# A change to a kernel

A Trainium2 kernel in raw Bass. Each change is traced through the code before it is run; then its result is given, and at the end why.

## The inputs

From the reference program:

~~~python
D_MODEL = 1024
BATCH = 1
SEQ = 1024
DEPTH = 1
FOX_HEADS = 8
FOX_HEAD_DIM = 64
FOX_WIDTH = FOX_HEADS * FOX_HEAD_DIM
Q_BLOCK = 128
RWKV_HEADS = 8
RWKV_HEAD_DIM = 64
RWKV_WIDTH = RWKV_HEADS * RWKV_HEAD_DIM
DECAY_LORA = 64
AAA_LORA = 64
GATE_LORA = 128
LN_X_EPS = 64e-5
N_BRANCHES = 2
SHIFT_WIDTH = 3 * RWKV_WIDTH + DECAY_LORA + AAA_LORA + GATE_LORA
IN_SPLITS = [FOX_WIDTH, 2 * FOX_WIDTH, 3 * FOX_WIDTH, 3 * FOX_WIDTH + FOX_HEADS,
             3 * FOX_WIDTH + FOX_HEADS + SHIFT_WIDTH]
D_IN = 3 * FOX_WIDTH + FOX_HEADS + SHIFT_WIDTH + N_BRANCHES * D_MODEL
RWKV_SPLITS = [RWKV_WIDTH, 2 * RWKV_WIDTH, 3 * RWKV_WIDTH, 3 * RWKV_WIDTH + DECAY_LORA,
               3 * RWKV_WIDTH + DECAY_LORA + AAA_LORA]
N_GROUPS = 4
EXPERTS_PER_GROUP = 8
N_EXPERTS = N_GROUPS * EXPERTS_PER_GROUP
TOP_K = 2
D_EXPERT = 512
MOE_BLOCK = 128
NORM_EPS = 1e-6
kernel_name = 'fox_rwkv7_hmoe_adaln_block'
~~~

The reference program's inputs, by name, type and shape:

~~~text
x: float32 [1, 1024, 1024]
c: float32 [1, 1024]
ada_w: float32 [1, 1024, 6144]
ada_b: float32 [1, 6144]
norm1_g: float32 [1, 1024]
w_in: float32 [1, 1024, 5384]
fox_forget_b: float32 [1, 8]
shift_mu: float32 [1, 1792]
rwkv_w0: float32 [1, 512]
rwkv_w2: float32 [1, 64, 512]
rwkv_a0: float32 [1, 512]
rwkv_a2: float32 [1, 64, 512]
rwkv_g2: float32 [1, 128, 512]
rwkv_k_k: float32 [1, 512]
rwkv_k_a: float32 [1, 512]
rwkv_r_k: float32 [1, 8, 64]
ln_x_g: float32 [1, 512]
ln_x_b: float32 [1, 512]
w_out_fox: float32 [1, 512, 1024]
w_out_rwkv: float32 [1, 512, 1024]
w_o: float32 [1, 1024, 1024]
norm2_g: float32 [1, 1024]
router_group_w: float32 [1, 1024, 4]
router_group_b: float32 [1, 4]
router_expert_w: float32 [1, 1024, 32]
router_expert_b: float32 [1, 32]
exp_w1: float32 [1, 32, 1024, 512]
exp_w3: float32 [1, 32, 1024, 512]
exp_w2: float32 [1, 32, 512, 1024]
final_g: float32 [1024]
~~~

## The kernel

This version passes the check below. Parts that the changes do not touch are left out, as marked.

~~~python
from contextlib import ExitStack
import numpy as np
import concourse.bass as bass
from concourse import mybir
F32 = mybir.dt.float32
F32R = mybir.dt.float32r
I32 = mybir.dt.int32
ALU = mybir.AluOpType
ACT = mybir.ActivationFunctionType
AX = mybir.AxisListType
P = 128
D = 1024
S = 1024
TT = S // P
KT = D // P
H = 8
HD = 64
W = H * HD
NC5 = 512
LORA = 64
GLORA = 128
SHIFT = 3 * W + 2 * LORA + GLORA
COL_V = 2 * W
COL_F = 3 * W
COL_R = COL_F + H
COL_G = COL_R + SHIFT
CHUNK = 64
G, EPG = 4, 8
E = G * EPG
FE = 512
NEG = -1.0e30
EPS = 1e-6
LN_EPS = 64e-5
EXPM05 = float(np.exp(-0.5))
# ... lines 35 to 41 stand in the diff
    POOL = 100
    def __init__(self, nc, ctx):
        self.nc = nc
        self.pool = [ctx.enter_context(nc.semaphore(f"stage_{i}")) for i in range(self.POOL)]
        self.lasting = {n: ctx.enter_context(nc.semaphore(n)) for n in LASTING + SOFTWARE_DMA}
        self.names = {}
    def __call__(self, name):
        if name in self.lasting:
            return self.lasting[name]
        return self.pool[self.names.setdefault(name, len(self.names))]
    def next_stage(self, stage):
        used = [self.pool[i].num for i in range(len(self.names))]
        self.names = {}
        assert used == list(range(used[0], used[0] + len(used)))
        with self.nc.Block(f"{stage}_cleared") as block:
            @block.gpsimd
            def _(pool):
                pool.sem_clear(range(used[0], used[0] + len(used)))
class Ring:
    def __init__(self, sig, ring, ins):
        self.sig, self.ring = sig, ring
        ada = ins["ada_w"][0].rearrange("(p k) n -> p k n", k=KT)
        w_in = ins["w_in"][0].rearrange("(k p) n -> p k n", p=P)
        mod = [("mod", j, ada[:, :, j * NC5:(j + 1) * NC5]) for j in range(12)]
        self.proj = [(("q", "k")[j], 0, w_in[:, :, j * NC5:(j + 1) * NC5]) for j in range(2)]
        self.proj += [("v", 0, w_in[:, :, COL_V:COL_V + NC5])]
        self.proj += [("rwkv", j, w_in[:, :, COL_R + j * NC5:COL_R + min((j + 1) * NC5, SHIFT)]) for j in range(-(-SHIFT // NC5))]
        self.proj += [("gate", j, w_in[:, :, COL_G + j * NC5:COL_G + (j + 1) * NC5]) for j in range(2 * D // NC5)]
        self.order = mod[:4]
        for i, c in enumerate(self.proj):
            self.order += [c] + mod[4 + i:5 + i] if i < 8 else [c]
        self.turn = {(kind, j): i for i, (kind, j, _) in enumerate(self.order)}
    def load(self, sp, turns):
        for i in turns:
            src = self.order[i][2]
            if i >= 2:
                sp.wait_ge(self.sig("ring_used"), i - 1)
            sp.dma_start(self.ring[:, i % 2, :, 0:src.shape[2]], src).then_inc(self.sig(f"chunk_in{i % 2}"), 16)
    def arrived(self, eng, i):
        eng.wait_ge(self.sig(f"chunk_in{i % 2}"), 16 * (i // 2 + 1))
    def accumulate(self, nc, dve, link, j, c_silu, dst):
        i = self.turn["mod", j]
        self.arrived(dve, i)
        link(nc.vector.tensor_scalar(dst, self.ring[:, i % 2, 0, :], c_silu[:, 0:1], None, ALU.mult))
        for k in range(1, KT):
            last = nc.vector.scalar_tensor_tensor(out=dst, in0=self.ring[:, i % 2, k, :], scalar=c_silu[:, k:k + 1],
                                                  in1=dst, op0=ALU.mult, op1=ALU.add)
            if k < KT - 1:
                link(last)
        last.then_inc(self.sig("ring_used"), 1)
        dve.wait_ge(self.sig("ring_used"), i + 1)
# ... lines 93 to 99 left out
def modulate(nc, sig, bank, const, keep, ins, dram, weights):
    h_hi, h_lo, c_silu = keep["h_hi"], keep["h_lo"], keep["c_silu"]
    HALF = TT // 2
    with ExitStack() as ctx:
        sb = lambda name, shape, dt=F32: ctx.enter_context(nc.sbuf_tensor(name, shape, dt))
        x_in = sb("x_in", [P, TT, D])
        acc = sb("mod_acc", [P, 2, D])
        full = sb("h_full", [P, 2, NC5])
        sq = sb("x_sq", [P, D])
# ... lines 109 to 113 left out
        zero = sb("zero_row", [1, SHIFT])
        block = ctx.enter_context(nc.Block("modulate"))
# ... lines 116 to 124 left out
        def _(pool):
            pool.dma_start(g1_col[:], ins["norm1_g"][0].rearrange("(k p) -> p k", p=P), allow_slow_non_contiguous=True).then_inc(sig("g1_in"), 16)
            pool.dma_start(b_col[:], ins["ada_b"][0, 0:2 * D].rearrange("(k p) -> p k", p=P), allow_slow_non_contiguous=True).then_inc(sig("adab_in"), 16)
# ... lines 128 to 135 left out
        def _(dve):
# ... lines 137 to 140 left out
            for t in range(TT):
                dve.wait_ge(sig("x_ss"), t + 1)
                ts(ss[:, t:t + 1], ss[:, t:t + 1], 1.0 / D, EPS, ALU.mult, ALU.add).then_inc(sig("x_ms"), 1)
# ... lines 144 to 202 left out
def project(nc, sig, bank, const, keep, ins, dram, weights):
    h_hi, h_lo, c_silu, mod_bc, ring = (keep[n] for n in ("h_hi", "h_lo", "c_silu", "mod_bc", "ring"))
    proj = weights.proj
    with ExitStack() as ctx:
        sb = lambda name, shape, dt=F32: ctx.enter_context(nc.sbuf_tensor(name, shape, dt))
# ... lines 208 to 217 left out
        block = ctx.enter_context(nc.Block("project"))
# ... lines 219 to 229 left out
        def _(dve):
            link = Link(dve, sig("dve_link_p"))
            tt, stt, ts = nc.vector.tensor_tensor, nc.vector.scalar_tensor_tensor, nc.vector.tensor_scalar
            def split(j):
# ... lines 234 to 236 left out
                tt(w_lo[:, j % 2, :, 0:n], ring[:, i % 2, :, 0:n], w_hi[:, j % 2, :, 0:n].bitcast(F32), ALU.subtract).then_inc(sig("ring_used"), 1)
# ... lines 238 to 339 left out
        def _(pe):
# ... lines 341 to 345 left out
            for j, (kind, num, src) in enumerate(proj):
                n = src.shape[2]
                pe.wait_ge(sig("ring_used"), weights.turn[kind, num] + 1)
# ... lines 349 to 363 left out
            pe.wait_ge(sig("ring_used"), len(weights.order))
# ... lines 365 to 369 left out
def attend(nc, sig, bank, const, keep, ins, dram, ready):
    psum = const["psum"]
    items = [(h, t) for h in range(H) for t in range(TT)]
    with ExitStack() as ctx:
        sb = lambda name, shape, dt=F32: ctx.enter_context(nc.sbuf_tensor(name, shape, dt))
# ... lines 375 to 386 left out
        block = ctx.enter_context(nc.Block("attend"))
# ... lines 388 to 390 left out
        def _(sp):
# ... lines 392 to 394 left out
            for h in range(H):
# ... lines 396 to 408 left out
                if h == 1:
                    load_recur(sp, sig, ready, ins, dram)
# ... lines 411 to 417 left out
        def _(pool):
# ... lines 419 to 423 left out
            prepare_recur(nc, pool, sig, ready, ins)
# ... lines 425 to 468 left out
                act.wait_ge(sig("flipped"), n + 1)
                if n >= 2:
                    act.wait_ge(sig("mixed"), n - 1)
                nc.scalar.activation(probs_t[:, n % 2, 0:cols], psum[:, 4 * NC5:4 * NC5 + cols], ACT.Copy).then_inc(sig("probs_t"), 1)
            for n, (h, t) in enumerate(items):
                act.wait_ge(sig("neg_max"), n + 1)
                if n >= 3:
                    act.wait_ge(sig("flipped"), n - 2)
                cols = (t + 1) * P
                nc.scalar.activation(probs[:, n % 3, 0:cols], logits[:, n % 2, 0:cols], ACT.Exp,
                                     bias=neg_max[:, n:n + 1], accum_out=row_sum[:, n:n + 1]).then_inc(sig("probs"), 1)
                if n >= 1:
                    evacuate(n - 1)
            evacuate(len(items) - 1)
        @block.vector
        def _(dve):
            def scale(n):
                dve.wait_ge(sig("probs"), n + 1)
                nc.vector.reciprocal(row_sum[:, n:n + 1], row_sum[:, n:n + 1]).then_inc(sig("row_scale"), 1)
                dve.wait_ge(sig("row_scale"), n + 1)
                if n >= 2:
                    dve.wait_ge(sig("flipped"), n - 1)
                nc.vector.tensor_scalar(diag[:, n % 2, :], const["ident"][:], row_sum[:, n:n + 1], None, ALU.mult).then_inc(sig("diag"), 1)
            def finish(m):
                h, half = m // 2, m % 2
                dve.wait_ge(sig("mixed"), TT * h + 4 * (half + 1))
                if h >= 2 and half == 0:
                    dve.wait_ge(sig(f"o_t_out{h % 2}"), 16 * (h // 2))
                nc.vector.tensor_copy(o_t[:, h % 2, half * NC5:(half + 1) * NC5], bank[6 + half][0:HD, :]).then_inc(sig("o_t"), 1)
            dve.wait_ge(sig("att_const"), 2)
            for n, (h, t) in enumerate(items):
                cols = (t + 1) * P
                lg = logits[:, n % 2, :]
                dve.wait_ge(sig("scores_full"), n + 1)
                if t == 0:
                    head_here(dve, h)
                if n >= 2:
                    dve.wait_ge(sig("probs"), n - 1)
                nc.vector.scalar_tensor_tensor(out=lg[:, 0:cols], in0=scores(n)[:, 0:cols], scalar=HD ** -0.5,
                                               in1=gate_bias[:, h % 2, 0:cols], op0=ALU.mult, op1=ALU.add).then_inc(sig("scores_read"), 1)
                dve.wait_ge(sig("scores_read"), n + 1)
                nc.vector.tensor_tensor(lg[:, t * P:cols], lg[:, t * P:cols], causal[:], ALU.add).then_inc(sig("masked"), 1)
                dve.wait_ge(sig("masked"), n + 1)
                nc.vector.tensor_reduce(neg_max[:, n:n + 1], lg[:, 0:cols], AX.X, ALU.max, negate=True).then_inc(sig("neg_max"), 1)
                if n >= 1:
                    scale(n - 1)
                if n >= 6 and n % 4 == 2:
                    finish(n // 4 - 1)
# ... lines 517 to 530 stand in the diff
        "off_t": sb("off_t", [P, 6, P]),
        "v_m": sb("v_m", [P, 2, 2, W]),
        "fm_bk": sb("fm_bk", [P, H, 2, P]),
        "sa": sb("sa", [P, 2, W]),
        "state": sb("state", [P, 2, H // 2, P]),
    }
def load_recur(sp, sig, ready, ins, dram):
    sp.dma_start(ready["cur"][:, 0, :], dram["p_rwkv"][1:1 + P, :]).then_inc(sig("cur_in"), 16)
    sp.dma_start(ready["prev"][:], dram["p_rwkv"][0:P, :]).then_inc(sig("prev_in"), 16)
    for i, n in enumerate(RECUR_ROWS):
        src = ins[n] if n != "rwkv_r_k" else ins[n].rearrange("l h d -> l (h d)")
        sp.dma_start(ready["rows"][:, i, :], src.partition_broadcast(P).rearrange("p a n -> p (a n)")).then_inc(sig("rows_in"), 16)
    sp.dma_start(ready["lora_w"][0:LORA, 0, :], ins["rwkv_w2"][0]).then_inc(sig("rows_in"), 16)
    sp.dma_start(ready["lora_w"][LORA:2 * LORA, 1, :], ins["rwkv_a2"][0]).then_inc(sig("rows_in"), 16)
    sp.dma_start(ready["gate_w"][:], ins["rwkv_g2"][0]).then_inc(sig("rows_in"), 16)
def prepare_recur(nc, pool, sig, ready, ins):
    link = Link(pool, sig("pool_link_a"))
    tri, off_t, in_chunk, lora_w = (ready[n] for n in ("tri", "off_t", "in_chunk", "lora_w"))
    def select(ap, pattern, cm, base, op):
        link(nc.gpsimd.affine_select(out=ap, in_=ap, compare_op=op, fill=0.0, base=base,
                                     pattern=pattern, channel_multiplier=cm))
    pool.dma_start(ready["mu_bc"][:], ins["shift_mu"].partition_broadcast(P).rearrange("p a n -> p (a n)")).then_inc(sig("mu_in"), 16)
    link(nc.gpsimd.memset(lora_w[LORA:2 * LORA, 0, :], 0.0))
    link(nc.gpsimd.memset(lora_w[0:LORA, 1, :], 0.0))
    for m in (tri, off_t, in_chunk):
        link(nc.gpsimd.memset(m[:], 1.0))
    for n in ("v_m", "fm_bk", "sa", "state"):
        link(nc.gpsimd.memset(ready[n][:], 0.0))
    select(in_chunk[:], [[-CHUNK, 2]], 1, 0, ALU.is_ge)
    select(in_chunk[:], [[CHUNK, 2]], -1, CHUNK - 1, ALU.is_ge)
    for i in range(2):
        m = tri[:, i, :].rearrange("p (c t) -> p c t", c=2)
        select(m, [[-CHUNK, 2], [0, CHUNK]], 1, 0, ALU.is_ge)
        select(m, [[CHUNK, 2], [0, CHUNK]], -1, CHUNK - 1, ALU.is_ge)
        select(m, [[CHUNK, 2], [1, CHUNK]], -1, 0, ALU.is_ge if i else ALU.is_gt)
    for i in range(6):
        n = 1 << i
        m = off_t[:, i, :].rearrange("p (b u v) -> p b u v", u=2, v=n)
        select(m, [[0, P // (2 * n)], [1, 2], [0, n]], 0, -1, ALU.is_ge)
        select(m, [[-2 * n, P // (2 * n)], [0, 2], [0, n]], 1, 0, ALU.is_ge)
        select(m, [[2 * n, P // (2 * n)], [0, 2], [0, n]], -1, n - 1, ALU.is_ge)
    pool.wait_ge(sig("mu_in"), 16)
    pool.wait_ge(sig("cur_in"), 16)
    pool.wait_ge(sig("prev_in"), 16)
    token_shift(nc, link, ready["cur"][:, 0, :], ready["prev"], ready["mu_bc"])
    pool.wait_ge(sig("rows_in"), 16 * (len(RECUR_ROWS) + 3))
def token_shift(nc, link, cur, prev, mu_bc):
# ... lines 578 to 584 stand in the diff
    with ExitStack() as ctx:
        sb = lambda name, shape: ctx.enter_context(nc.sbuf_tensor(name, shape, F32))
        cur, prev, mu_bc, rows, lora_w, gate_w, in_chunk, tri, off_t = (
            ready[n] for n in ("cur", "prev", "mu_bc", "rows", "lora_w", "gate_w", "in_chunk", "tri", "off_t"))
        v_m, fm_bk, sa, state = (ready[n] for n in ("v_m", "fm_bk", "sa", "state"))
        w0, a0, k_k, k_a, r_k, ln_g, ln_b = (rows[:, i, :] for i in range(len(RECUR_ROWS)))
        lora = sb("lora", [P, 2 * P])
        lora_t = sb("lora_t", [P, 2 * P])
        gate = sb("rw_gate", [P, 2, W])
        sw = sb("sw", [P, W])
        aa = sb("aa", [P, W])
        p_in = sb("p_in", [P, W])
        p_inv = sb("p_inv", [P, W])
        p_ex = sb("p_ex", [P, W])
        p_end = sb("p_end", [P, 3, PAIRS, 2])
        kk = sb("kk", [P, W])
        kp = sb("kp", [P, W])
        tmp = sb("rw_tmp", [P, W])
        norm_k = sb("norm_k", [P, H])
        norm_y = sb("norm_y", [P, H])
        bonus = sb("bonus", [P, H])
        bonus_v = sb("bonus_v", [P, 3, W])
        tm = sb("tm", [P, 2, 4, W])
        fm_ar = sb("fm_ar", [P, 2, PAIRS, 2, P])
        gram_a = sb("gram_a", [P, H, 2, P])
        gram_r = sb("gram_r", [P, 2, H, 2, P])
        inv = sb("inv", [P, H, P])
        inv_t = sb("inv_t", [P, 2, H, P])
        a_off = sb("a_off", [P, 2, H, P])
        grow = sb("grow", [P, H, P])
        xv = keep["mod_bc"][:, 4, :].rearrange("p (b n) -> p b n", b=2)
        w_t = sb("w_t", [P, PAIRS, P])
        y = sb("rw_y", [P, 2, W])
        block = ctx.enter_context(nc.Block("recur"))
        def heads(ap, n=HD):
            return ap.rearrange("p (h d) -> p h d", d=n)
        def head(h):
            return slice(h * HD, (h + 1) * HD)
        def pair(j):
            return slice(j * P, (j + 1) * P)
        def tokens(ch):
            return slice(ch * CHUNK, (ch + 1) * CHUNK)
        def at(t, *pieces):
            if 0 <= t < TT:
                for piece in pieces:
                    piece(t)
        @block.sync
        def _(sp):
            def load(t):
                if t >= 2:
                    sp.wait_ge(sig("tm"), 4 * (t - 1))
                    sp.wait_ge(sig("v_m"), t - 1)
                sp.dma_start(cur[:, t % 2, :], dram["p_rwkv"][1 + t * P:1 + (t + 1) * P, :]).then_inc(sig(f"cur_in{t % 2}"), 16)
                if t >= 2:
                    sp.wait_ge(sig("shifted"), t - 1)
                sp.dma_start(prev[:], dram["p_rwkv"][t * P:(t + 1) * P, :]).then_inc(sig("prev_in"), 16)
            def store(t):
                sp.wait_ge(sig("tile_done"), t + 1)
                sp.dma_start(dram["o_rwkv"][t * P:(t + 1) * P, :], y[:, t % 2, :]).then_inc(sig(f"o_out{t % 2}"), 16)
# ... lines 644 to 649 stand in the diff
        @block.gpsimd
        def _(pool):
            link = Link(pool, sig("pool_link_r"))
            def shift(t):
                pool.wait_ge(sig(f"cur_in{t % 2}"), 16 * ((t + 1) // 2))
                pool.wait_ge(sig("prev_in"), 16 * t)
                token_shift(nc, link, cur[:, t % 2, :], prev, mu_bc)
                nc.gpsimd.nop().then_inc(sig("shifted"), 1)
            def part_v(t):
                if t >= 1:
                    pool.wait_ge(sig("shifted"), t)
                if t >= 2:
                    pool.wait_ge(sig("y_sum"), t - 1)
                c = cur[:, t % 2, 2 * W:3 * W]
                link(nc.gpsimd.tensor_copy(v_m[tokens(0), t % 2, 0, :], c[tokens(0), :]))
                nc.gpsimd.tensor_copy(v_m[tokens(1), t % 2, 1, :], c[tokens(1), :]).then_inc(sig("v_m"), 1)
                pool.wait_ge(sig("v_m"), t + 1)
            def key_norm(t):
                pool.wait_ge(sig("kk_ss"), t + 1)
                nc.gpsimd.tensor_tensor(norm_k[:], norm_k[:], const["neghalf"][:], ALU.pow).then_inc(sig("kk_rn"), 1)
            def y_norm(t):
                pool.wait_ge(sig("y_var"), t + 1)
                nc.gpsimd.tensor_tensor(norm_y[:], norm_y[:], const["neghalf"][:], ALU.pow).then_inc(sig("y_rstd"), 1)
            def y_gate(t):
                yt = y[:, t % 2, :]
                pool.wait_ge(sig("y_scaled"), t + 1)
                link(nc.gpsimd.tensor_tensor(yt, yt, bonus_v[:, t % 3, :], ALU.add))
                pool.wait_ge(sig("gate"), t + 1)
                nc.gpsimd.tensor_tensor(yt, yt, gate[:, t % 2, :], ALU.mult).then_inc(sig("tile_done"), 1)
            def off(i):
                def piece(t):
                    n = LEVELS * t + i
                    for g in range(2):
                        if i == 0:
                            pool.wait_ge(sig("gram"), 2 * (H * t + 4 * (g + 1)))
                        if n >= 2:
                            pool.wait_ge(sig("grow_full"), 2 * (n - 2) + g + 1)
                        hs = slice(4 * g, 4 * g + 4)
                        nc.gpsimd.tensor_tensor(a_off[:, n % 2, hs], gram_a[:, hs, 0, :],
                                                off_t[:, i + 1, :].unsqueeze(1).to_broadcast([P, 4, P]), ALU.mult).then_inc(sig("a_off"), 1)
                return piece
            for t in range(-1, TT + 1):
                at(t, off(1))
                at(t + 1, key_norm)
                at(t, off(2), off(3), off(4))
                at(t + 2, shift)
                at(t - 1, y_norm)
# ... lines 697 to 700 left out
        def _(act):
            def copy(out, ps, name):
                nc.scalar.activation(out, ps, ACT.Copy).then_inc(sig(name), 1)
            def lora_in(t):
                c = cur[:, t % 2, :]
                if t >= 1:
                    act.wait_ge(sig("shifted"), t)
                nc.scalar.activation(lora[:, 0:LORA], c[:, 3 * W:3 * W + LORA], ACT.Tanh).then_inc(sig("lora"), 1)
                copy(lora[:, LORA:2 * LORA], c[:, 3 * W + LORA:3 * W + 2 * LORA], "lora")
                nc.scalar.activation(lora[:, P:2 * P], c[:, 3 * W + 2 * LORA:SHIFT], ACT.Tanh, scale=0.5).then_inc(sig("lora"), 1)
# ... lines 711 to 806 left out
        def _(pe):
# ... lines 808 to 816 left out
            def decay_logit(t):
# ... lines 818 to 820 left out
                mm(bank[5], lora_t[:, 0:P], lora_w[:, 0, :], start=True, stop=True).then_inc(sig("z_full"), 1)
            def rate_logit(t):
                mm(bank[4], lora_t[:, 0:P], lora_w[:, 1, :], start=True, stop=True).then_inc(sig("a_full"), 1)
# ... lines 824 to 834 left out
            def flip(j):
                def piece(t):
                    if j == 0:
                        pe.wait_ge(sig("tm"), 4 * (t + 1))
# ... lines 839 to 842 left out
                    for i in range(4):
                        last = nc.tensor.transpose(bank[4 + j % 2][:, i * P:(i + 1) * P], tm[:, t % 2, i, pair(j)], ident[:])
# ... lines 845 to 870 left out
            def keys_v(t):
                pe.wait_ge(sig("gram"), 2 * H * (t + 1))
                pe.wait_ge(sig("v_m"), t + 1)
                for ch in range(2):
                    for h in range(H):
                        last = mm(bank[5][tokens(ch), head(h)], gram_a[:, h, 1, tokens(ch)], v_m[:, t % 2, ch, head(h)],
# ... lines 877 to 916 left out
            def w_rows(t):
# ... lines 918 to 920 left out
                for h in range(H):
                    rows_h = slice(h % 2 * HD, (h % 2 + 1) * HD)
                    last = mm(bank[7][rows_h, pair(h // 2)], tm[:, t % 2, 0, head(h)], inv_t[:, t % 2, h, :], start=True, stop=True)
# ... lines 924 to 942 left out
            def advance(ch):
                def piece(t):
                    pe.wait_ge(sig("sa"), 2 * t + ch + 1)
                    for j in range(PAIRS):
                        mm(bank[7][:, pair(j)], tm[:, t % 2, 3, pair(j)], v_m[:, t % 2, ch, pair(j)], start=True, stop=False)
                        last = mm(bank[7][:, pair(j)], tm[:, t % 2, 2, pair(j)], sa[:, ch, pair(j)], start=False, stop=True)
                    last.then_inc(sig("state_full"), 1)
                return piece
            def out(ch):
                def piece(t):
                    tok = tokens(ch)
                    for h in range(H):
                        ps = bank[6][tok, head(h)]
                        mm(ps, gram_r[:, t % 2, h, 1, tok], v_m[:, t % 2, ch, head(h)], start=False, stop=False)
# ... lines 957 to 995 left out
        def _(dve):
# ... lines 997 to 1001 left out
            def rkv(t):
                return (cur[:, t % 2, i * W:(i + 1) * W] for i in range(3))
# ... lines 1004 to 1012 left out
            def bias(t):
                dve.wait_ge(sig("z_full"), t + 1)
                tt(sw[:], bank[5], w0, ALU.add).then_inc(sig("z_biased"), 1)
                dve.wait_ge(sig("a_full"), t + 1)
# ... lines 1017 to 1028 left out
            def key_vectors(t):
# ... lines 1030 to 1034 left out
                stt(out=tm[:, b, 0, :], in0=kk[:], scalar=-1.0, in1=p_ex[:], op0=ALU.mult, op1=ALU.mult).then_inc(sig("tm"), 1)
                tt(tm[:, b, 1, :], r, p_in[:], ALU.mult).then_inc(sig("tm"), 1)
                tt(tm[:, b, 2, :], aa[:], p_inv[:], ALU.mult).then_inc(sig("tm"), 1)
                tt(tm[:, b, 3, :], kp[:], p_inv[:], ALU.mult).then_inc(sig("tm"), 1)
# ... lines 1039 to 1068 left out
                    for g in range(2):
                        dve.wait_ge(sig("grow_full"), 2 * (LEVELS * t + i) + g + 1)
                        tt(grow[:, 4 * g:4 * g + 4], heads(bank[g], P), ident_h, ALU.add).then_inc(sig("grow"), 1)
                return piece
            def advance(ch):
                def piece(t):
                    n = 2 * t + ch
                    dve.wait_ge(sig("state_full"), n + 1)
                    nxt = state[:, 1 - ch]
                    halves = [(slice(h * HD, (h + 1) * HD), slice(h * HD, (h + 1) * HD)) for h in range(2)]
                    for ks, vs in halves:
                        last = tt(nxt[ks, :, vs], heads(bank[7], P)[ks, :, vs], state[ks, ch, :, vs], ALU.add)
                        if ks.start == 0:
                            link(last)
                    mark(last, "state_read", n + 1)
                    for ks, vs in halves:
                        last = tt(nxt[ks, :, vs], nxt[ks, :, vs], p_end[ks, t % 3, :, ch:ch + 1].to_broadcast([HD, PAIRS, HD]), ALU.mult)
                        if ks.start == 0:
                            link(last)
                    mark(last, "state", n + 1)
                return piece
            def y_moments(t):
                yt = y[:, t % 2, :]
                dve.wait_ge(sig("y_sum"), t + 1)
                link(nc.vector.tensor_reduce(norm_y[:], heads(yt), AX.X, ALU.add))
                link(ts(norm_y[:], norm_y[:], 1.0 / HD, None, ALU.mult))
                link(tt(heads(yt), heads(yt), norm_y[:].unsqueeze(2).to_broadcast([P, H, HD]), ALU.subtract))
                link(tt(tmp[:], yt, yt, ALU.mult))
                link(nc.vector.tensor_reduce(norm_y[:], heads(tmp[:]), AX.X, ALU.add))
                ts(norm_y[:], norm_y[:], 1.0 / HD, LN_EPS, ALU.mult, ALU.add).then_inc(sig("y_var"), 1)
            def y_finish(t):
                yt = y[:, t % 2, :]
                dve.wait_ge(sig("y_rstd"), t + 1)
                link(tt(heads(yt), heads(yt), norm_y[:].unsqueeze(2).to_broadcast([P, H, HD]), ALU.mult))
                link(tt(yt, yt, ln_g, ALU.mult))
                mark(tt(yt, yt, ln_b, ALU.add), "y_scaled", t + 1)
            for t in range(-1, TT + 1):
                at(t + 1, gate_half)
                at(t, grown(0))
                at(t + 1, unit_keys, bias)
                at(t, grown(1))
                at(t - 1, advance(0))
                at(t + 1, rates, bonuses, bonus_values)
                at(t, grown(2))
                at(t + 1, key_vectors)
                at(t - 1, advance(1))
                at(t, grown(3))
                at(t - 1, y_moments, y_finish)
# ... lines 1117 to 1126 stand in the diff
        outward(nc, sig, bank, const, keep, ins, dram, raw, mixed_t)
def load_rows(sp, sig, raw, first, src):
    src = src.rearrange("(k p) n -> p k n", p=P)
    for k in range(0, src.shape[1], 2):
        sp.dma_start(raw[:, first + k:first + k + 2, :], src[:, k:k + 2, :]).then_inc(sig(f"raw_in{(first + k) // 2}"), 16)
def blend(nc, sig, bank, const, ins, dram, raw, mixed_t):
    ident, psum = const["ident"], const["psum"]
    WK = W // P
    with ExitStack() as ctx:
        sb = lambda name, shape, dt=F32: ctx.enter_context(nc.sbuf_tensor(name, shape, dt))
        w_r = sb("bl_w_r", [P, 2, KT, D], F32R)
        gates = sb("bl_gates", [P, 2, 2 * D])
        o_in = sb("bl_o_in", [P, 2, 2, W])
        o_r = sb("bl_o_r", [P, 2, 2, 2, W], F32R)
        mixed = sb("bl_mixed", [P, 2, D])
        block = ctx.enter_context(nc.Block("blend"))
        @block.sync
        def _(sp):
            def load(t):
                b = t % 2
                rows = slice(t * P, (t + 1) * P)
                if t >= 2:
                    sp.wait_ge(sig("o_fox_lo"), t - 1)
                    sp.wait_ge(sig("o_flipped"), t - 1)
                sp.dma_start(o_in[:, b, 1, :], dram["o_rwkv"][rows, :]).then_inc(sig(f"o_rwkv_in{b}"), 16)
                sp.dma_start(o_in[:, b, 0, :].rearrange("p (k t) -> p k t", t=P),
                             dram["o_fox_t"][:, rows].rearrange("(k p) t -> p k t", p=P)).then_inc(sig(f"o_fox_in{b}"), 16)
            def load_gates(t):
# ... lines 1155 to 1163 stand in the diff
            sp.wait_ge(sig("w_lo"), KT)
            load_rows(sp, sig, raw, 0, ins["w_o"][0])
            load(2)
            for t in range(2, TT):
                if t + 1 < TT:
                    load(t + 1)
                load_gates(t)
            for c in range(KT // 2):
                sp.wait_ge(sig(f"raw_in{c}"), 32)
        @block.tensor
        def _(pe):
            def flip(t):
                pe.wait_ge(sig(f"o_rwkv_in{t % 2}"), 16 * (t // 2 + 1))
                if t >= 2:
                    pe.wait_ge(sig("o_rwkv_lo"), t - 1)
                for k in range(WK):
                    last = nc.tensor.transpose(bank[t % 2][:, k * P:(k + 1) * P], o_in[:, t % 2, 1, k * P:(k + 1) * P], ident[:])
                last.then_inc(sig("o_flipped"), 1)
            def branches(t):
                pe.wait_ge(sig("o_fox_lo"), t + 1)
                pe.wait_ge(sig("o_rwkv_lo"), t + 1)
                for half in range(2):
                    cols = slice(half * NC5, (half + 1) * NC5)
                    if t >= 1:
                        pe.wait_ge(sig("branches_read"), 2 * (t - 1) + half + 1)
                    for j in range(2):
                        if t == 0 and half == 0:
                            pe.wait_ge(sig("w_lo"), WK * (j + 1))
                        o = [o_r[:, t % 2, j, i, :] for i in range(2)]
                        last = matmul3(nc, bank[4 + 2 * half + j],
                                       [([o[i][:, k * P:(k + 1) * P] for i in range(2)], [w_r[:, i, j * WK + k, cols] for i in range(2)])
                                        for k in range(WK)])
                    last.then_inc(sig("branches_full"), 1)
            def turn(t):
                pe.wait_ge(sig("mixed"), 2 * (t + 1))
                if t >= 1:
                    pe.wait_ge(sig("mixed_t"), t)
                for k in range(KT):
                    last = nc.tensor.transpose(psum[:, 2 * NC5 + k * P:2 * NC5 + (k + 1) * P], mixed[:, t % 2, k * P:(k + 1) * P], ident[:])
                last.then_inc(sig("mixed_flipped"), 1)
            flip(0)
            for s in range(TT + 1):
                if s + 1 < TT:
                    flip(s + 1)
                if s < TT:
                    branches(s)
                if s >= 1:
                    turn(s - 1)
        @block.scalar
        def _(act):
# ... lines 1214 to 1223 left out
            def weights_high(ks):
                for k in ks:
                    if k % 2 == 0:
                        act.wait_ge(sig(f"raw_in{k // 2}"), 16)
                    copy(w_r[:, 0, k, :], raw[:, k, :], "w_hi")
            weights_high(range(WK))
            high(0)
            weights_high(range(WK, KT))
# ... lines 1232 to 1238 left out
        def _(dve):
# ... lines 1240 to 1246 left out
            def weights_low(ks):
                for k in ks:
                    dve.wait_ge(sig("w_hi"), k + 1)
                    tt(w_r[:, 1, k, :], raw[:, k, :], w_r[:, 0, k, :].bitcast(F32), ALU.subtract).then_inc(sig("w_lo"), 1)
            def gate(t):
                dve.wait_ge(sig(f"gates_in{t % 2}"), 16 * (t // 2 + 1))
                for half in range(2):
# ... lines 1254 to 1259 left out
                    g2 = g[:, D + half * NC5:D + (half + 1) * NC5]
# ... lines 1261 to 1264 left out
            weights_low(range(WK))
            low(0)
            weights_low(range(WK, KT))
# ... lines 1268 to 1271 left out
def outward(nc, sig, bank, const, keep, ins, dram, raw, mixed_t):
# ... lines 1273 to 1275 left out
    with ExitStack() as ctx:
        sb = lambda name, shape, dt=F32: ctx.enter_context(nc.sbuf_tensor(name, shape, dt))
        w_r = sb("ow_w_r", [P, 2, KT, D], F32R)
# ... lines 1279 to 1281 left out
        x_in = sb("ow_x", [P, 2, D])
        squares = sb("ow_squares", [P, D])
        x_mid = sb("ow_x_mid", [P, 2, D])
        h_mid = sb("ow_h_mid", [P, 2, D])
# ... lines 1286 to 1288 left out
        block = ctx.enter_context(nc.Block("outward"))
# ... lines 1290 to 1311 left out
        def w_o_banks(t):
            return psum[:, (t % 2) * D:(t % 2 + 1) * D]
# ... lines 1314 to 1357 left out
        def _(act):
# ... lines 1359 to 1365 left out
            for k in range(KT):
                copy(w_r[:, 0, k, :], raw[:, k, :], "w_hi")
# ... lines 1368 to 1382 left out
        def _(dve):
# ... lines 1384 to 1387 left out
            def residual(t):
# ... lines 1389 to 1399 left out
                ts(ms[:, t:t + 1], ms[:, t:t + 1], 1.0 / D, EPS, ALU.mult, ALU.add).then_inc(sig("ow_ms"), 1)
# ... lines 1401 to 1405 left out
            for k in range(KT):
                dve.wait_ge(sig("w_hi"), k + 1)
                tt(w_r[:, 1, k, :], raw[:, k, :], w_r[:, 0, k, :].bitcast(F32), ALU.subtract).then_inc(sig("w_lo"), 1)
# ... lines 1409 to 1417 left out
def route(nc, sig, bank, const, keep, ins, dram):
# ... lines 1419 to 1421 left out
    with ExitStack() as ctx:
        sb = lambda name, shape, dt=F32: ctx.enter_context(nc.sbuf_tensor(name, shape, dt))
        ones = sb("rt_ones", [P, P])
        before = sb("rt_before", [P, P])
# ... lines 1426 to 1461 left out
        block = ctx.enter_context(nc.Block("route"))
# ... lines 1463 to 1605 left out
def experts(nc, sig, bank, const, keep, ins, dram):
# ... lines 1607 to 1610 left out
    with ExitStack() as ctx:
        sb = lambda name, shape, dt=F32: ctx.enter_context(nc.sbuf_tensor(name, shape, dt))
        x_in = sb("ex_x", [P, 2, D])
        x_t = sb("ex_x_t", [P, 2, 2, KT, P], F32R)
        w_r = sb("ex_w_r", [P, RING, 2, D], F32R)
# ... lines 1616 to 1618 left out
        y = sb("ex_y", [P, 2, D])
        idx = sb("ex_idx", [P, 2, 2], I32)
        spare = sb("ex_spare", [P, 1])
        block = ctx.enter_context(nc.Block("experts"))
# ... lines 1623 to 1626 left out
        def slots(eng, slot):
            inner = eng.value_load(blocks[0:1, 0:1], min_val=E // 2 - 2, max_val=BLOCKS // 2 - 2)
# ... lines 1629 to 1631 left out
            with eng.Fori(1, inner + 1) as j:
                slot((1, j), (0, j), (0, j + 1))
                slot((0, j + 1), (1, j), (1, j + 1))
            slot((1, inner + 1), (0, inner + 1), None)
        @block.sync
        def _(sp):
            inner = sp.value_load(blocks[0:1, 0:1], min_val=E // 2 - 2, max_val=BLOCKS // 2 - 2)
            with sp.Fori(0, inner + 1) as i:
# ... lines 1640 to 1647 left out
        def _(pool):
# ... lines 1649 to 1666 left out
            inner = pool.value_load(blocks[0:1, 0:1], min_val=E // 2 - 2, max_val=BLOCKS // 2 - 2)
# ... lines 1668 to 1674 left out
            with pool.Fori(0, inner) as j:
# ... lines 1676 to 1679 left out
            store(1, inner)
            store(0, inner + 1)
            store(1, inner + 1)
            for q in range(2):
                pool.wait_ge(sig(f"y_out{q}"), 16 * (inner + 2))
# ... lines 1685 to 1737 left out
        def _(act):
            def copy(out, src):
                return nc.scalar.activation(out, src, ACT.Copy)
            def x_hi(par, pair):
                act.wait_ge(sig(f"x_flipped{par}"), pair + 1)
                copy(x_t[:, par, 0].rearrange("p k t -> p (k t)"), psum[:, 0:D]).then_inc(sig(f"x_hi{par}"), 1)
# ... lines 1744 to 1786 left out
        def _(dve):
            def low(out, whole, high):
                return nc.vector.tensor_tensor(out, whole, high.bitcast(F32), ALU.subtract)
            def x_lo(par, pair):
                dve.wait_ge(sig(f"x_hi{par}"), pair + 1)
                parts = [x_t[:, par, i].rearrange("p k t -> p (k t)") for i in range(2)]
                low(parts[1], psum[:, 0:D], parts[0]).then_inc(sig(f"x_lo{par}"), 1)
# ... lines 1794 to 1822 left out
def combine(nc, sig, bank, const, keep, ins, dram, out):
# ... lines 1824 to 1826 left out
    with ExitStack() as ctx:
        sb = lambda name, shape: ctx.enter_context(nc.sbuf_tensor(name, shape, F32))
        squares = sb("cb_squares", [P, D])
        ms = sb("cb_ms", [P, TT])
        block = ctx.enter_context(nc.Block("combine"))
# ... lines 1832 to 1864 left out
        def _(dve):
            tt, stt, ts = nc.vector.tensor_tensor, nc.vector.scalar_tensor_tensor, nc.vector.tensor_scalar
            for s in range(TT + 2):
# ... lines 1868 to 1881 left out
                    stt(out=x_in[:, t, :], in0=x_in[:, t, :], scalar=ms[:, t:t + 1], in1=mod_bc[:, 4, :], op0=ALU.mult, op1=ALU.mult).then_inc(sig("cb_out"), 1)
                if 1 <= s <= TT:
                    dve.wait_ge(sig("cb_ss"), s)
                    ts(ms[:, s - 1:s], ms[:, s - 1:s], 1.0 / D, EPS, ALU.mult, ALU.add).then_inc(sig("cb_ms"), 1)
def constants(nc, sig, const):
    with nc.Block("constants") as block:
        @block.gpsimd
        def _(pool):
            nc.gpsimd.memset(const["ident"][:], 0.0).then_inc(sig("const_set"), 1)
            nc.gpsimd.memset(const["ones"][:], 1.0).then_inc(sig("const_set"), 1)
            nc.gpsimd.memset(const["neghalf"][:], -0.5).then_inc(sig("const_set"), 1)
            pool.wait_ge(sig("const_set"), 1)
            nc.gpsimd.affine_select(out=const["ident"][:], in_=const["ident"][:], compare_op=ALU.not_equal, fill=1.0,
                                    base=0, pattern=[[-1, P]], channel_multiplier=1).then_inc(sig("const_set"), 1)
            pool.wait_ge(sig("const_set"), 4)
def build(nc, ins, out):
    dram = {
        "p_rwkv": nc.dram_tensor("p_rwkv", (S + 1, SHIFT), F32, kind="Internal").ap(),
        "qk": nc.dram_tensor("qk", (2, 2, W, S), F32, kind="Internal").ap(),
        "v": nc.dram_tensor("v", (S, W), F32, kind="Internal").ap(),
        "ncum": nc.dram_tensor("ncum", (H, S), F32, kind="Internal").ap(),
        "o_fox_t": nc.dram_tensor("o_fox_t", (W, S), F32, kind="Internal").ap(),
        "o_rwkv": nc.dram_tensor("o_rwkv", (S, W), F32, kind="Internal").ap(),
        "gates": nc.dram_tensor("gates", (S, 2 * D), F32, kind="Internal").ap(),
        "x_mid": nc.dram_tensor("x_mid", (S, D), F32, kind="Internal").ap(),
        "h_mid": nc.dram_tensor("h_mid", (S, D), F32, kind="Internal").ap(),
        "pair_rows": nc.dram_tensor("pair_rows", (2 * S, D), F32, kind="Internal").ap(),
    }
    with ExitStack() as ctx:
        sig = Signals(nc, ctx)
        psum = ctx.enter_context(nc.psum_tensor("psum", [P, 8 * NC5], F32))
        bank = [psum[:, i * NC5:(i + 1) * NC5] for i in range(8)]
        sb = lambda name, shape, dt=F32: ctx.enter_context(nc.sbuf_tensor(name, shape, dt))
        const = {"ident": sb("ident", [P, P]), "ones": sb("ones", [P, P]), "neghalf": sb("neghalf", [P, H]), "psum": psum}
        keep = {"mod_bc": sb("mod_bc", [P, 5, D])}
        keep["logits"] = keep["mod_bc"][:, 4, 0:TT * (G + E)].rearrange("p (t e) -> p t e", e=G + E)
        constants(nc, sig, const)
        sig.next_stage("constants")
        with ExitStack() as early:
            sbe = lambda name, shape, dt=F32: early.enter_context(nc.sbuf_tensor(name, shape, dt))
            keep["ring"] = sbe("w_ring", [P, 2, KT, NC5])
            keep["h_hi"] = sbe("h_hi", [P, KT, S], F32R)
            keep["h_lo"] = sbe("h_lo", [P, KT, S], F32R)
            keep["c_silu"] = sbe("c_silu", [P, KT])
            weights = Ring(sig, keep["ring"], ins)
            modulate(nc, sig, bank, const, keep, ins, dram, weights)
            sig.next_stage("modulate")
# ... lines 1929 to 1941 stand in the diff
            keep["pair_w"] = sbl("pair_w", [P, TT, 2])
            keep["blocks"] = sbl("blocks", [1, 1 + BLOCKS], I32)
            keep["row_token"] = sbl("row_token", [P, BLOCKS], I32)
            keep["row_pair"] = sbl("row_pair", [P, BLOCKS], I32)
            keep["w13"] = sbl("w13", [P, 2, KT, 2, FE])
            keep["w2"] = sbl("w2", [P, 2, FE // P, D])
            route(nc, sig, bank, const, keep, ins, dram)
            sig.next_stage("route")
            experts(nc, sig, bank, const, keep, ins, dram)
            sig.next_stage("experts")
            combine(nc, sig, bank, const, keep, ins, dram, out)
INPUTS = ["x", "c", "ada_w", "ada_b", "norm1_g", "w_in", "fox_forget_b", "shift_mu", "rwkv_w0", "rwkv_w2", "rwkv_a0",
          "rwkv_a2", "rwkv_g2", "rwkv_k_k", "rwkv_k_a", "rwkv_r_k", "ln_x_g", "ln_x_b", "w_out_fox", "w_out_rwkv",
          "w_o", "norm2_g", "router_group_w", "router_group_b", "router_expert_w", "router_expert_b", "exp_w1",
          "exp_w3", "exp_w2", "final_g"]
def kernel(**inputs):
    import numpy as _np
    import concourse.bacc as _bacc
    from concourse import mybir as _mybir
    from concourse.bass_utils import run_bass_kernel_spmd as _run
    nc = _bacc.Bacc("TRN2", target_bir_lowering=False, num_devices=1)
    arrays, aps = {}, {}
    for name in INPUTS:
        a = _np.ascontiguousarray(inputs[name])
        arrays[f"in_{name}"] = a
        aps[name] = nc.dram_tensor(f"in_{name}", a.shape, _mybir.dt.from_np(a.dtype), kind="ExternalInput").ap()
    out = nc.dram_tensor("out", (1, S, D), F32, kind="ExternalOutput").ap()
    build(nc, aps, out)
    r = _run(nc, [arrays], core_ids=[0])
    return r.results[0]["out"]
~~~

## The check

Each version is built for the chip and then run in the instruction-level simulator with its race detector on. The run must end, and the outputs must be finite and agree with the reference within bounds. A version can fail by a data race, a semaphore race, a deadlock, NaN or inf, wrong values, a read of memory that it has not written, or a refusal by the build. The simulator fills memory that was never written with NaN and refuses most reads of bytes that still belong to an earlier tile. The race detector takes semaphore waits and drains, with what follows from them, as order. Queue order serves between TensorE's matmuls and transposes, except in the row-tile case below; on another engine it does not order a compute instruction's write after an earlier compute instruction's read, whatever the distance. It also counts as data races, when nothing orders them, two engines on one PSUM bank and 32-partition quadrant, reads included; two matmuls from different row tiles of one tiling mode into one bank and quadrant; and two Pool instructions in which different Q7 cores both read or both write the same 16 partitions, the cores being counted from each operand's start partition. A wait on an engine's compute instruction covers its earlier compute instructions. Most reads of SBUF or PSUM bytes last written under another tensor's name are refused, padding included.

## Change 1, to the kernel above

~~~diff
--- before.py
+++ after.py
@@ -35,7 +35,8 @@
 OVERFLOW_BLOCKS = 2 * S // P
 BLOCKS = E + OVERFLOW_BLOCKS
 ROWS = BLOCKS * P
-LASTING = ("chunk_in0", "chunk_in1", "ring_used", "w13_in00", "w13_in01", "w13_in10", "w13_in11", "w2_in0", "w2_in1")
+LASTING = ("chunk_in0", "chunk_in1", "ring_used", "raw_in0", "raw_in1", "raw_in2", "raw_in3",
+           "w13_in00", "w13_in01", "w13_in10", "w13_in11", "w2_in0", "w2_in1")
 SOFTWARE_DMA = ("g1_in", "adab_in", "fb_in", "wf_in", "g2_in", "zrow_out", "mu_in", "x_mid_out0", "x_mid_out1",
                 "h_mid_out0", "h_mid_out1", "x_in_e0", "x_in_e1", "y_out0", "y_out1")
 class Signals:
@@ -517,14 +518,17 @@
             scale(len(items) - 1)
             finish(2 * H - 1)
 RECUR_ROWS = ["rwkv_w0", "rwkv_a0", "rwkv_k_k", "rwkv_k_a", "rwkv_r_k", "ln_x_g", "ln_x_b"]
-def recur_buffers(nc, ctx):
+def recur_buffers(nc, ctx, raw):
+    flat = raw[:].rearrange("p k n -> p (k n)")
+    ends = np.cumsum([0, 2 * SHIFT, SHIFT, SHIFT, 2 * W])
+    cur, prev, mu_bc, lora_w = (flat[:, int(a):int(b)] for a, b in zip(ends, ends[1:]))
     sb = lambda name, shape: ctx.enter_context(nc.sbuf_tensor(name, shape, F32))
     return {
-        "cur": sb("rw_cur", [P, 2, SHIFT]),
-        "prev": sb("rw_prev", [P, SHIFT]),
-        "mu_bc": sb("mu_bc", [P, SHIFT]),
+        "cur": cur.rearrange("p (b n) -> p b n", b=2),
+        "prev": prev,
+        "mu_bc": mu_bc,
+        "lora_w": lora_w.rearrange("p (a n) -> p a n", a=2),
         "rows": sb("rw_rows", [P, len(RECUR_ROWS), W]),
-        "lora_w": sb("lora_w", [P, 2, W]),
         "gate_w": sb("gate_w", [P, W]),
         "in_chunk": sb("in_chunk", [P, 2]),
         "tri": sb("tri", [P, 2, P]),
@@ -578,7 +582,7 @@
     link(nc.gpsimd.tensor_tensor(prev[:], prev[:], cur, ALU.subtract))
     link(nc.gpsimd.tensor_tensor(prev[:], prev[:], mu_bc[:], ALU.mult))
     link(nc.gpsimd.tensor_tensor(cur, cur, prev[:], ALU.add))
-def recur(nc, sig, bank, const, keep, ready, dram):
+def recur(nc, sig, bank, const, keep, ins, ready, raw, dram):
     ident = const["ident"]
     LEVELS = 5
     PAIRS = H // 2
@@ -644,6 +648,13 @@
             load(1)
             for t in range(TT + 1):
                 at(t + 2, load)
+                if t == TT:
+                    sp.wait_ge(sig("shifted"), TT - 1)
+                    sp.wait_ge(sig("tm"), 4 * TT)
+                    sp.wait_ge(sig("v_m"), TT)
+                    sp.wait_ge(sig("a_full"), TT)
+                    load_rows(sp, sig, raw, 0, ins["w_out_fox"][0])
+                    load_rows(sp, sig, raw, W // P, ins["w_out_rwkv"][0])
                 at(t - 1, store)
             for b in range(2):
                 sp.wait_ge(sig(f"o_out{b}"), 16 * TT // 2)
@@ -1117,10 +1128,9 @@
                 at(t + 1, masked(0, 1))
                 at(t, grown(4))
                 at(t + 1, masked(2, 3), first(0), masked(4, 5, 6, 7), first(1))
-def merge(nc, sig, bank, const, keep, ins, dram):
+def merge(nc, sig, bank, const, keep, ins, dram, raw):
     with ExitStack() as ctx:
         sb = lambda name, shape: ctx.enter_context(nc.sbuf_tensor(name, shape, F32))
-        raw = sb("mg_raw", [P, KT, D])
         mixed_t = sb("mg_mixed_t", [P, KT, S])
         blend(nc, sig, bank, const, ins, dram, raw, mixed_t)
         sig.next_stage("blend")
@@ -1155,9 +1165,7 @@
                 if t >= 2:
                     sp.wait_ge(sig("mixed"), 2 * (t - 1))
                 sp.dma_start(gates[:, t % 2, :], dram["gates"][t * P:(t + 1) * P, :]).then_inc(sig(f"gates_in{t % 2}"), 16)
-            load_rows(sp, sig, raw, 0, ins["w_out_fox"][0])
             load(0)
-            load_rows(sp, sig, raw, WK, ins["w_out_rwkv"][0])
             load_gates(0)
             load(1)
             load_gates(1)
@@ -1929,13 +1937,15 @@
             project(nc, sig, bank, const, keep, ins, dram, weights)
             sig.next_stage("project")
         with ExitStack() as mid:
-            ready = recur_buffers(nc, mid)
-            attend(nc, sig, bank, const, keep, ins, dram, ready)
-            sig.next_stage("attend")
-            recur(nc, sig, bank, const, keep, ready, dram)
-            sig.next_stage("recur")
-        merge(nc, sig, bank, const, keep, ins, dram)
-        sig.next_stage("merge")
+            raw = mid.enter_context(nc.sbuf_tensor("raw", [P, KT, D], F32))
+            with ExitStack() as inner:
+                ready = recur_buffers(nc, inner, raw)
+                attend(nc, sig, bank, const, keep, ins, dram, ready)
+                sig.next_stage("attend")
+                recur(nc, sig, bank, const, keep, ins, ready, raw, dram)
+                sig.next_stage("recur")
+            merge(nc, sig, bank, const, keep, ins, dram, raw)
+            sig.next_stage("merge")
         with ExitStack() as late:
             sbl = lambda name, shape, dt=F32: late.enter_context(nc.sbuf_tensor(name, shape, dt))
             keep["dest"] = sbl("dest", [P, TT, 2], I32)
~~~

### Trace

1. The diff, hunk by hunk.
 - `LASTING` gains `raw_in0` to `raw_in3`, four more semaphores kept outside the stage pool.
 - `recur_buffers` takes `raw`. `cur`, `prev`, `mu_bc` and `lora_w` become views of `raw`, and their four own tensors go.
 - `recur` takes `ins` and `raw`.
 - The sync queue of `recur` gains, at `t == TT`, four waits and two `load_rows` calls into `raw`.
 - `merge` receives `raw` and loses `mg_raw`.
 - `blend` loses its two first `load_rows` calls.
 - `build` allocates `raw` in `mid` and puts the recurrence buffers in a nested stack.

2. Semaphores. `__call__` returns `self.lasting[name]` before it looks in the pool, so `raw_in0..3` are never in `self.names` and never in the cleared range. The pool semaphores are made first, so `used == list(range(...))` still holds. Declared counts: 100 + 9 + 15 = 124 before, 128 after, against the 256 per core that the Trainium skill gives on its architecture page. This closes.

3. View bounds. `SHIFT` = 3*512 + 2*64 + 128 = 1792. The sizes are 3584, 1792, 1792 and 1024, so `ends` is 0, 3584, 5376, 7168, 8192. `raw` holds 8*1024 = 8192 elements per partition, so the views tile it exactly, with no overlap. `cur` splits as b=2 by 1792 and `lora_w` as a=2 by 512. Offsets are multiples of 4 bytes. Each view keeps dim 0 as partitions, with later dims inside the row.

4. Use of the views. The code writes `prev[:]`, `mu_bc[:]`, `cur[:, t % 2, :]`, `lora_w[LORA:2 * LORA, 0, :]`. All of these index an access pattern, which takes the same slices as a handle. `ready["cur"][:, 0, :]` is two-dimensional, as before. Start partitions are unchanged, so quadrants are too.

5. Who writes the bytes first? `cur` slot 0 and `prev` come by DMA in `load_recur`, slot 1 by `load(1)` in `recur`. `mu_bc` comes by Pool DMA, waited for by `mu_in` 16. `lora_w` has four parts: `[0:64, 0]` and `[64:128, 1]` by DMA, `[64:128, 0]` and `[0:64, 1]` by memset. Nothing is left as NaN. All writes and reads are under the one tensor `raw`, so the check on another tensor's name is not provoked.

6. Space. The removed tensors take 14336 + 7168 + 7168 + 4096 = 32768 bytes per partition, and `raw` takes 8192*4 = 32768. In `merge`, `mg_raw` was also 32768. The peak does not grow in `attend`, `recur`, `blend` or `outward`. The nested `inner` stack releases the recurrence buffers before `merge` allocates `mixed_t`, and `raw`, entered first, outlives it.

7. Can the new loads overwrite `prev` or `mu_bc` too early? In the Pool loop `at(t + 2, shift)` runs for t = -1..8, giving shift(1) to shift(7). Tile 0 is shifted in `prepare_recur`. Each ends with `nc.gpsimd.nop().then_inc(sig("shifted"), 1)`, so the total is 7 = `TT - 1`, the value waited for. A nop is sequencer-only, and the Trainium skill warns on its PSUM page that such an increment is not completion. Here each arithmetic instruction in `token_shift` sits in `link(...)`. The body of `Link` is left out, but its name, its construction with an engine and a semaphore, and the dependent instructions after each call show a signal followed by a wait. `load` also relies on `shifted` to overwrite `prev`, so the nop's meaning is shared. The last read of `mu_bc` and the last write of `cur` precede the seventh increment.

8. Can they overwrite `cur` too early? The readers are four engines.
 - Pool `part_v(t)` copies `c` into `v_m`. Its first copy is linked, and the second increments `v_m`. PE waits `v_m` to t + 1 for t up to 7, so the total is 8. SP waits for `TT` = 8.
 - DVE reads `r`, `k`, `v` through `rkv`. The loop order is `unit_keys, bias`, then `rates, bonuses, bonus_values`, then `key_vectors`, whose last of four increments on tile 7 makes `tm` 32 = `4 * TT`. A wait on it covers the earlier DVE instructions. The functions after it in the loop (`advance`, `grown`, `y_moments`, `y_finish`, `masked`, `first`) use other buffers as far as printed.
 - ACT reads `c` in `lora_in` three times. The only explicit SP wait touching this path is on `a_full` and `tm`.

9. Does the third ACT read, the gate Tanh, lie under those waits? `lora` counts three per tile, but the PE waits on it are left out. The decay path is: logits on PE, `z_biased` on DVE, then the activation on ACT and back to DVE. The ACT activation that consumes `z_biased` follows `lora_in` of the same tile, since that logit is made from what `lora_in` wrote. `tm` rests on that result through `p_in` and `p_ex`. The exact ACT lines are left out. Yet `load(t)` lets a DMA overwrite the same slot on `tm` at `4 * (t - 1)` and `v_m` at t - 1, which states the same release for tile t - 2; at `4 * TT` it is the same condition for tile 7. The readers were not changed, so this closes by that matching count.

10. `lora_w` was never overwritten before, so it needs its own release. Its readers are `decay_logit` (`lora_w[:, 0, :]`, increments `z_full`) and `rate_logit` (`lora_w[:, 1, :]`, increments `a_full`). SP waits `a_full` at 8, once per tile for eight tiles. If the decay matmul were issued after the rate matmul, `bias` still waits `z_full` at t + 1 before `tm`, so `tm` 32 covers it also. Both reads are ordered before the DMA.

11. Could the waits stall the queue? SP at t = 7 runs `store(6)`; at t = 8 it waits for shifted 7, tm 32, v_m 8 and a_full 8, then runs `store(7)`. The `y` slot of tile 7 needs at most the store of tile 5, already issued. `shifted` 7 needs `load(7)`, issued at t = 5. None of the four depends on `store(7)`. No cycle.

12. The loads and their signals. `load_rows(..., 0, w_out_fox)` has src [128, 4, 1024], k = 0 and 2, signalling `raw_in0` and `raw_in1`. With first 4, k gives `raw_in2` and `raw_in3`. Each gets 16. SP does not wait for them in `recur`, so they may be in flight when the block ends. The clear touches only pool semaphores, so a late increment meets no clear.

13. `blend`. ACT waits `raw_in{k // 2}` at 16 on even k, then copies to `w_hi`. DVE waits `w_hi` before reading `raw`, so its order after the DMA follows. SP waits `w_lo` at 8 before loading `w_o`, so all waits for 16 are over before a second increment can arrive. At the end SP waits 32 on each, and that is 16 + 16. `outward` reads `raw` after that. With `load_rows` gone, `load(0)` comes first and has no condition at t < 2; `WK` is still defined.

14. No fault was found. The riskiest new access is the DMA of `w_out_rwkv` over `lora_w` and `mu_bc`. It is closed by `sp.wait_ge(sig("a_full"), TT)` and `sp.wait_ge(sig("shifted"), TT - 1)`. What remains uncertain is a left-out reader of `cur` outside the `tm` and `v_m` release. The forecast is a pass.

Verdict before the run: it passes the check (chance of passing: 90 in 100).

### Result

The version passed the check.

## Why change 1 passed

A near version deadlocked:

~~~text
DeadlockException: Deadlock detected!
simulate(): machine quiescent with 29 timeline(s) still parked — deadlock:
  core 0 I-11225: parked on SemWait { wait: SyncWait { sync_type: semaphore, id: 106, ant_name: Some("stage_6"), wait_mode: sem_ge_imm, wait_value: Some(8), wait_reg: None }, receive_overhead_ns: 0 }
  core 0 I-11283: parked on SemWait { wait: SyncWait { sync_type: semaphore, id: 111, ant_name: Some("stage_11"), wait_mode: sem_ge_imm, wait_value: Some(1), wait_reg: None }, receive_overhead_ns: 12 }
[cut]
~~~

From that version to this one:

~~~diff
--- before.py
+++ after.py
@@ -36,5 +36,6 @@
 BLOCKS = E + OVERFLOW_BLOCKS
 ROWS = BLOCKS * P
-LASTING = ("chunk_in0", "chunk_in1", "ring_used", "w13_in00", "w13_in01", "w13_in10", "w13_in11", "w2_in0", "w2_in1")
+LASTING = ("chunk_in0", "chunk_in1", "ring_used", "raw_in0", "raw_in1", "raw_in2", "raw_in3",
+           "w13_in00", "w13_in01", "w13_in10", "w13_in11", "w2_in0", "w2_in1")
 SOFTWARE_DMA = ("g1_in", "adab_in", "fb_in", "wf_in", "g2_in", "zrow_out", "mu_in", "x_mid_out0", "x_mid_out1",
                 "h_mid_out0", "h_mid_out1", "x_in_e0", "x_in_e1", "y_out0", "y_out1")
~~~

The easiest break is that `raw_in0` to `raw_in3` are incremented in one stage and awaited in the next. `recur` issues `load_rows(sp, sig, raw, 0, ins["w_out_fox"][0])`, while `blend` waits on `raw_in{k // 2}` at 16. The rule is in the code: `next_stage` sets `self.names = {}` and clears the used pool semaphores, while names in `LASTING` return from `self.lasting` and keep their count.

The near version lacks the four names, so both stages draw them from the pool. Counting `blend`'s names in the order of its sync block gives `w_lo` index 6, the `raw_in` names 7 to 10, and `o_fox_lo` 11. In `blend` they start at zero, and their first increment is the `w_o` load, which stands behind `sp.wait_ge(sig("w_lo"), KT)`. ACT's `weights_high` needs 16 first, and `w_lo` needs ACT's `w_hi`: a cycle. The message agrees: `stage_6` with value 8 is that SP wait. `stage_11` with value 1 is likely PE's `o_fox_lo` wait in `branches(0)`; the message prints no engine, and ACT's own wait is not in the printed part.

With lasting names the two weight loads leave 16 on each, `w_o` makes 32, and the final wait `32` fits. Overwriting the four views is guarded by the waits: `a_full` and `tm` for `lora_w`, `shifted` for `prev` and `mu_bc`, `tm` and `v_m` for `cur`.

On a chip. No chip run of this version is shown, and a pass in the simulator leaves that open.

The trace in hindsight. The forecast was right. Steps 2, 12 and 13 decided it: the names stay out of the pool, are not cleared, and run 16 then 32. The trace did not spell out that a pool name would restart at zero in `blend`, which is the near version's fault; it named the overwrite of `lora_w` and `mu_bc` as the riskiest access instead.

Step 8 is false in "The readers are four engines": it lists three readers of `cur`, namely Pool, DVE and ACT, and PE only reads the `v_m` copy.

Steps 7 and 9 leaned on left-out lines, the body of `Link` and the ACT activations after `lora_in`. The pass settles for the simulator that no race was found there.

To carry over. When a load is moved into an earlier stage than its wait, check that its semaphore keeps its identity and count across the stage's clear and renaming, and that every old reader of the destination is awaited.
